# A change to a kernel

A Trainium2 kernel in raw Bass. Each change is traced through the code before it is run; then its result is given, and at the end why.

## The inputs

From the reference program:

~~~python
D_MODEL = 1024
BATCH = 1
SEQ = 128
DEPTH = 1
DEC_BATCH = 1
DEC_SEQ = 512
PAST_LEN = 128
GRID_W = 64
EPS = 1e-6
POOL_WIDTH = 256
POOL_GROUPS = 4
POOL_WINDOWS = (2, 4, 8, 16)
HYENA_WIDTH = 256
HYENA_BANDS = 16
HYENA_EMB = 1 + 2 * HYENA_BANDS
HYENA_FFN = 64
SCONV_WIDTH = 256
NA_HEADS = 8
NA_HEAD_DIM = 64
NA_WIDTH = NA_HEADS * NA_HEAD_DIM
NA_ROWS = 8
NA_COLS = 16
QBLK_COLS = 16
KBLK_COLS = 32
CTX_QBLK = 128
N_BRANCH = 4
IN_WIDTH = POOL_WIDTH + 3 * HYENA_WIDTH + 3 * SCONV_WIDTH + 3 * NA_WIDTH
MOE_GROUPS = 4
MOE_EXPERTS_PER_GROUP = 8
MOE_TOP_K = 2
MOE_D_FF = 256
kernel_name = 'hybrid_dit_step'
~~~

The reference program's inputs, by name, type and shape:

~~~text
x_prompt: float32 [1, 128, 1024]
x_sample: float32 [1, 512, 1024]
cache_k: float32 [1, 1, 128, 8, 64]
cache_v: float32 [1, 1, 128, 8, 64]
c: float32 [1, 1024]
c_ctx: float32 [1024]
w_ada: float32 [1, 1024, 6144]
b_ada: float32 [1, 6144]
norm_mix: float32 [1, 1024]
w_in: float32 [1, 1024, 3328]
w_gate: float32 [1, 1024, 4096]
b_gate: float32 [1, 4096]
pool_w: float32 [1, 4, 64, 64]
pool_scale: float32 [1, 256]
hyena_conv: float32 [1, 3, 768]
hyena_f1: float32 [1, 33, 64]
hyena_fb1: float32 [1, 64]
hyena_f2: float32 [1, 64, 64]
hyena_fb2: float32 [1, 64]
hyena_f3: float32 [1, 64, 256]
hyena_freq: float32 [1, 64]
hyena_decay: float32 [1, 256]
hyena_bias: float32 [1, 256]
sconv_w: float32 [1, 3, 256]
na_rpb: float32 [1, 8, 15, 31]
w_br_a: float32 [1, 256, 1024]
w_br_b: float32 [1, 256, 1024]
w_br_c: float32 [1, 256, 1024]
w_br_d: float32 [1, 512, 1024]
w_out: float32 [1, 1024, 1024]
norm_ffn: float32 [1, 1024]
w_route_group: float32 [1, 1024, 4]
b_route_group: float32 [1, 4]
w_route_exp: float32 [1, 4, 1024, 8]
b_route_exp: float32 [1, 4, 8]
w_e_gate: float32 [1, 4, 8, 1024, 256]
w_e_up: float32 [1, 4, 8, 1024, 256]
w_e_down: float32 [1, 4, 8, 256, 1024]
norm_final: float32 [1024]
~~~

## The kernel

This version passes the check below. Parts that the changes do not touch are left out, as marked.

~~~python
from contextlib import ExitStack
import numpy as np
import concourse.bass as bass
from concourse import mybir
F32 = mybir.dt.float32
U32 = mybir.dt.uint32
I32 = mybir.dt.int32
ALU = mybir.AluOpType
ACT = mybir.ActivationFunctionType
AX = mybir.AxisListType
P = 128
D = 1024
KD = D // P
TC, TL = 128, 512
T = TC + TL
NT = T // P
GRID_W = 64
HEADS, HD = 8, 64
NG, NE, FF = 4, 8, 256
EXPERTS = NG * NE
# ... lines 21 to 34 left out
TAB = 640
CHUNK = [[(64, 128, 1), (0, 64, 4)], [(0, 128, 1), (128, 128, 2)], [(0, 128, 2), (128, 128, 3)],
         [(0, 128, 3), (128, 64, 5)]]
CAP = 64
HD2 = D // 2
BLOCKS = -(-T // CAP)
LIST = BLOCKS * CAP
NPAIR = 2 * T
# ... lines 43 to 45 left out
RANKS = list(range(FIXED))
for _i in range(WIDE - FIXED):
    RANKS += _narrow[3 * _i:3 * _i + 3] + [FIXED + _i]
RANKS += _narrow[3 * (WIDE - FIXED):]
BLOCK = [(pos, b) for pos, rank in enumerate(RANKS) for b in range(2 if rank < WIDE else 1)]
# ... lines 51 to 56 stand in the diff
V_CHUNKS = (11, 12)
CHUNK_OF = {at // P + i: c for c, at in enumerate(CHUNKS) if c < 11 for i in range(2)}
SLOT = {t: n % 8 for n, t in enumerate([2, 3, 4, 5, 6, 7, 8, 9, 10, 11, 12, 13, 0, 1])}
BRANCHES = [(0, 0, 2), (2, 2, 2), (1, 1, 2), (3, 3, 4)]
PAIRS = [4, 6, 8, 10, 12, 0, 14, 16, 18, 20]
HALF = T // 2
# ... lines 63 to 65 left out
    at, out = 0, {}
# ... lines 67 to 71 left out
CB = layout([("ident", P), ("ones", P), ("before", P), ("negdist", NT), ("gid", NG),
             ("eid", NE), ("slot0", EXPERTS), ("pair", 2 * NT), ("invwin", 2), ("edge", 2 * 4 * PAD),
             ("eps", 1), ("thr", BLOCKS - 1), ("blk", 2 * (BLOCKS - 1)), ("iota", NOV), ("half", 1), ("half_", 1), ("place", 2 * CAP), ("key", EXPERTS),
# ... lines 75 to 77 left out
def constants():
    f = np.float32
    blob = np.zeros((P, CB["_"][1]), f)
    def put(name, v):
        blob[:v.shape[0], CB[name][0]:CB[name][1]] = v
# ... lines 83 to 87 left out
    put("negdist", -dist.reshape(NT, P).T)
# ... lines 89 to 91 left out
    put("pair", np.stack([s * T + t * P + i for s in range(2) for t in range(NT)], 1))
# ... lines 93 to 102 left out
    put("eps", np.full((P, 1), EPS))
    put("thr", np.tile(CAP * (np.arange(BLOCKS - 1) + 1.0), (P, 1)))
    e, b = i[:32, None], np.arange(BLOCKS - 1)[None, :] + 1
    put("blk", np.stack([e + 0 * b, e * LIST + b * CAP], 2).reshape(32, -1))
    put("iota", np.tile(np.arange(NOV), (P, 1)))
    put("place", np.tile(np.arange(2 * CAP), (P, 1)))
    put("half_", i[:, None] // CAP)
    put("half", 4.0 * NPAIR + (i[:, None] // CAP))
    first = np.arange(EXPERTS)
    key = (EXPERTS - 1.0 - first) + np.where(first < FIXED, 2.0 ** 20 * (FIXED - first), 0.0)
# ... lines 113 to 116 left out
    def odd_dft(L):
# ... lines 118 to 120 left out
        b = a[L // 2:L // 2 + L].T * 1.0
# ... lines 122 to 138 left out
    def window(block, pieces):
        q = QC * block + i[:, None] % QC
        first = np.clip(q - 8, 0, GRID_W - 16)
# ... lines 142 to 206 left out
RING, HELD = 4, 2
SLOTF = 2048
# ... lines 209 to 226 left out
def build(nc, I, O):
    with ExitStack() as ctx:
        def sb(name, n, parts=P, dt=F32):
            return ctx.enter_context(nc.sbuf_tensor(name, [parts, n], dt))
        def sem(name):
            return ctx.enter_context(nc.semaphore(name))
# ... lines 233 to 238 left out
        ssq, rms, rstd = small[:, 10:15], small[:, 15:20], small[:, 20:25]
# ... lines 240 to 243 left out
        RR = sb("ring_region", (RING + HELD) * SLOTF)
        RY = sb("mixer_region", 6 * T)
        RQ = sb("qkv_region", 12 * T)
        RP = sb("padded_region", 8 * WPAD)
        RD = sb("dft_region", 8 * NBL + 2 * NBC + 6 * TL + 2 * TC)
        RB = sb("bias_region", 1792)
        RH = sb("hyena_region", 8800)
        def c_(name, parts=P):
            return cb[0:parts, CB[name][0]:CB[name][1]]
# ... lines 253 to 264 left out
        x1 = RQ[:, 4 * T:12 * T].rearrange("p (t d) -> p t d", t=NT)
# ... lines 266 to 276 left out
        apart = RH[:, 8192:8704].rearrange("p (h n) -> p h n", h=2)
# ... lines 278 to 282 left out
        merged = RD[:, 0:KD * T].rearrange("p (k t) -> p k t", k=KD)
        UF = RH[:, 0:2560].rearrange("p (t c) -> p t c", t=NT)
        hsp = RH[:, 2560:3072].rearrange("p (i c) -> p i c", i=2)
        tsp = RH[:, 3072:4096].rearrange("p (i c) -> p i c", i=4)
        cvt = RH[:, 2560:2560 + 2 * WPAD].rearrange("p (i t) -> p i t", i=2)
        ysp = RH[:, 4096:6144].rearrange("p (i c) -> p i c", i=8)
        env = RH[:, 4096:4096 + 1280].rearrange("p (t c) -> p t c", t=NT)
        x0 = RH[:, 6144:6144 + 2 * WPAD].rearrange("p (i t) -> p i t", i=2)
        uc = RH[:, 6144 + 2 * WPAD:6144 + 4 * WPAD].rearrange("p (i t) -> p i t", i=2)
        sn = RH[0:64, 6144:6144 + 4 * T].rearrange("p (i t) -> p i t", i=4)
        bias = [RB[:, TAB * h:TAB * (h + 1)] if h < 2 else RH[:, TAB * (h - 2):TAB * (h - 1)] for h in range(HEADS)]
        hb = 6 * TAB
        raw = [RQ[:, 256 * h:256 * (h + 1)] if h < 2 else RH[:, hb + 1536 + 256 * (h % 2):hb + 1792 + 256 * (h % 2)]
               for h in range(HEADS)]
        RW = [RQ[:, 512:512 + TAB], RH[:, hb + 2048:hb + 2048 + TAB]]
        ckr = RH[:, hb:hb + 512]
        cvr = RH[:, hb + 512:hb + 1024]
        ckT = RH[:, hb + 1024:hb + 1536].rearrange("p (j t) -> p j t", j=4)
        s_sb = RP[:, 0:2 * T].rearrange("p (i t) -> p i t", i=2)
        pT = RP[:, 2 * T:2 * T + 6 * P].rearrange("p (i k q) -> p i k q", i=2, k=3)
        vtile = [vrow[:, t, :] for t in range(4)] + [vrow[0:64, 4, :], RP[0:64, 2 * T + 6 * P:2 * T + 6 * P + HEADS * HD]]
        gate = RP[:, 4 * T:6 * T].rearrange("p (i t) -> p i t", i=2)
        gtmp = RP[:, 6 * T:7 * T]
        orow = RP[:, 7 * T:7 * T + P]
        krow = RP[:, 7 * T + P:7 * T + P + 512]
        rowb = RH[:, 0:8 * D].rearrange("p (i d) -> p i d", i=8)
        h2row = RY[:, 0:2 * D].rearrange("p (i d) -> p i d", i=2)
        junk = RY[:, 2 * D:3 * D]
        pwb = ctx.enter_context(nc.sbuf_tensor("pool_w_blocks", [P, 2, P], F32))
        wA = small[:, 0:5]
        wB = small[:, 5:10]
# ... lines 314 to 327 left out
        r5 = [take(5) for _ in range(12)]
# ... lines 329 to 335 left out
        idx = [RB[:, EXPERTS * b:EXPERTS * (b + 1)] for b in range(2)]
        idxo = RB[:, 64:66]
        slotu = RB[:, 70:80]
        idsel = RB[:, 128:448].rearrange("p (n e) -> p n e", e=EXPERTS)
        ranked = RB[:, 448:608].rearrange("p (t e) -> p t e", e=EXPERTS)
        idxT = RB[0:EXPERTS, 1056:1312]
        perm = RB[0:EXPERTS, 736:768]
        keys = RB[0:EXPERTS, 768:800]
        kcol, rank, narrow = RB[0:EXPERTS, 800:801], RB[0:EXPERTS, 801:802], RB[0:EXPERTS, 802:803]
        expert_ids = RB[0:1, 832:864]
# ... lines 346 to 351 stand in the diff
        Tx = [[(held[:, quarter * i:quarter * (i + 1)] if i < 3 else T4s[late]).rearrange("p (k t) -> p k t", k=KD // 2)
               for i in range(4)] for late in range(2)]
        Sx = [[x[:, 512 * i:512 * (i + 1)].rearrange("p (k m) -> p k m", k=KD // 2) for i in range(3)]
              for x in (RQ[:, 2432:2432 + 1536], RP[:, 0:1536])]
# ... lines 356 to 379 left out
            return out
        pair_ps = [ctx.enter_context(nc.psum_tensor(f"pair{i}", [P, 1024], F32)) for i in range(4)]
        rows_d = nc.dram_tensor("mod_rows", [64, P], F32, kind="Internal").ap()
        hid_d = nc.dram_tensor("h2_pairs", [NPAIR, D], F32, kind="Internal").ap()
# ... lines 384 to 389 stand in the diff
        ring_full = [sem(f"ring_full{i}") for i in range(RING + HELD)]
        blob_in, vecs_in, x_in, filt_in, dft_in, cache_in, bias01_in, pw_in, route_in, nfin_in = (
            sem(n) for n in ("blob_in", "vecs_in", "x_in", "filt_in", "dft_in", "cache_in", "bias01_in",
                             "pw_in", "route_in", "nfin_in"))
        rows_out, rows_in, list_init, list_out, places_done, perm_done = (
            sem(n) for n in ("rows_out", "rows_in", "list_init", "list_out", "places_done", "perm_done"))
        rpb_out, cond_in, ada_summed = sem("rpb_out"), sem("cond_in"), sem("modulation_summed")
        win_in, val_out, val_in = sem("window_in"), sem("values_out"), sem("values_in")
        h2_out = [sem(f"h2_out{i}") for i in range(2)]
        bias_in = [sem(f"bias_in{i}") for i in range(2)]
        x_again, kv_out, y_out = sem("x_again"), sem("kv_out"), sem("y_out")
        dve_own, act_own, pool_own = sem("dve_own"), sem("act_own"), sem("pool_own")
        (vec_done, scT_done, ssq_done, rms_done, xn_done, mod1_done, modulated, ident_in, rows_cleared, sin_in, sin_out, env_done, filt_done,
         abs_done, conv_done, u_done, hs_done, ysp_done, ya_pooled, yb_done, yc_done, padded_read, bias_ready01,
         bias_ready, exp_in, exp_out, merged_add, orow_done, mod_done, x1_done, ssq2_done, rms2_done,
         h2a_done, h2_done, gexp_in, gexp_out, mask_done, slots_done, flags_done, sel_done, list_ready) = (
            sem(n) for n in ("vec_done", "scT_done", "ssq_done", "rms_done", "xn_done", "mod1_done", "modulated", "ident_in", "rows_cleared", "sin_in",
# ... lines 407 to 409 left out
                             "x1_done", "ssq2_done", "rms2_done", "h2a_done", "h2_done", "gexp_in", "gexp_out",
# ... lines 411 to 423 left out
        class Own:
            def __init__(self, eng, s):
                self.eng, self.s, self.n = eng, s, 0
            def put(self, ins):
                self.n += 1
                ins.then_inc(self.s, 1)
            def wait(self):
                self.eng.wait_ge(self.s, self.n)
            def link(self, ins):
                self.put(ins)
                self.wait()
        wsets = [(RR[:, 0:4096], RR[:, 4096:5120], RR[:, 5120:6144]),
                 (RR[:, 6144:10240], RR[:, 10240:11264], RR[:, 11264:12288]),
                 (RA[:, 0:4096], RD[:, 0:D], RD[:, D:2 * D]), (RD[:, 2048:6144], RQ[:, 0:D], RQ[:, D:2 * D]),
                 (RH[:, 4096:8192], RA[:, 4096:5120], RY[:, 2816:3840])]
# ... lines 439 to 441 left out
        BUFS = 4
        USES = [len(range(u, NBLK, BUFS)) for u in range(BUFS)]
        xg = [RY[:, HD2 * i:HD2 * (i + 1)] for i in range(BUFS)]
        sil, hid, hidT = ([RY[:, 2 * D + P * (2 * n + i):2 * D + P * (2 * n + i + 1)] for i in range(2)]
                          for n in range(3))
        xgT = [RP[:, 2 * D + HD2 * i:2 * D + HD2 * (i + 1)].rearrange("p (k h b) -> p k h b", k=4, h=2)
               for i in range(2)]
        yg = [RP[:, 3 * D + HD2 * i:3 * D + HD2 * (i + 1)] for i in range(BUFS)]
        w_full = [sem(f"expert_weights{i}") for i in range(SETS)]
        wd_full = [sem(f"expert_second_weights{i}") for i in range(SETS)]
        xg_full = [sem(f"gathered{i}") for i in range(BUFS)]
        y_sent = [sem(f"scattered{i}") for i in range(BUFS)]
        xT_full, xT_free, gu_full, gu_free, dn_full, dn_free, sil_done, ht_full, ht_free, ids_ready = (
            sem(n) for n in ("moe_x_turned", "moe_x_drained", "moe_up_full", "moe_up_free", "moe_down_full",
                             "moe_down_free", "moe_silu_done", "moe_hidden_turned", "moe_hidden_drained",
                             "expert_ids_ready"))
        scatters_done, pool_steps = sem("scatters_done"), sem("pool_steps")
        input_sums, weight_sums, product_kept = (
            sem(n) for n in ("input_sums", "weight_sums", "product_kept"))
        flags_counted, further_turned = sem("further_counted"), sem("further_listed")
        FC_PS, FL_PS = pair_ps[2][:, 2 * P:3 * P], pair_ps[2][:, HD2 + 2 * P:HD2 + 3 * P]
# ... lines 463 to 472 stand in the diff
            return eng.value_load(ovi[0:1, 2 * NOV:2 * NOV + 1].bitcast(I32), min_val=0, max_val=NOV)
        @block.sync
        def _(sp):
            w_in, w_gate, w_out, w_ada = I["w_in"][0], I["w_gate"][0], I["w_out"][0], I["w_ada"][0]
            sp.dma_start(cb[:, 0:P], I["blob"][:, 0:P]).then_inc(ident_in, 16)
            sp.dma_start(cb[:, P:], I["blob"][:, P:]).then_inc(blob_in, 16)
            sp.dma_start(xrow[:, 0, :], I["x_prompt"][0]).then_inc(x_in, 16)
            sp.dma_start(xrow[:, 1:NT, :], I["x_sample"][0].rearrange("(t p) d -> p t d", p=P)).then_inc(x_in, 16)
            for name, _ in LOADS:
                at_slot, _, reader = PLACE[name]
                if reader:
                    computed(sp, reader)
                slot, landed = ring[at_slot], ring_full[at_slot]
                if name[0] in ("branch", "wout"):
                    src = w_out if name[0] == "wout" else [I["w_br_a"], I["w_br_c"], I["w_br_b"], I["w_br_d"]][name[1]][0]
                    at = 2 * P * name[-1]
                    sp.dma_start(slot.rearrange("p (k n) -> p k n", k=2),
                                 src[at:at + 2 * P, :].rearrange("(k p) n -> p k n", p=P)
                                 ).then_inc(landed, 16)
                else:
# ... lines 493 to 496 left out
                    else:
                        src, at = w_gate, D * BRANCHES[name[1]][1] + CW_ * name[2]
                    sp.dma_start(slot.rearrange("p (k n) -> p k n", k=KD),
                                 src[:, at:at + CW_].rearrange("(k p) n -> p k n", p=P)
                                 ).then_inc(landed, 16)
                if name == ("branch", 3, 1):
                    computed(sp, ("O", 4 * NT - 1))
                    sp.wait_ge(kv_out, 32)
                    sp.dma_start(x1[:, 0, :], I["x_prompt"][0]).then_inc(x_again, 16)
                    sp.dma_start(x1[:, 1:NT, :], I["x_sample"][0].rearrange("(t p) d -> p t d", p=P)
# ... lines 507 to 510 left out
            def load_one(dst, src, e, done):
                sp.dma_start(dst, src[e] if isinstance(e, int) else
                             src[bass.ds(e, 1)].rearrange("a p k n -> (a p) k n")).then_inc(done, 16)
            def load_up(e, s, done):
                load_one(wsets[s][0][:, 0], wg, e, done)
                load_one(wsets[s][0][:, 1], wu, e, done)
            def load_down(e, s, done):
                for f in range(2):
                    src = wd[e][:, f, :] if isinstance(e, int) else wd[bass.ds(e, 1)].rearrange("a p k n -> (a p) k n")[:, f, :]
                    sp.dma_start(wsets[s][2][f], src).then_inc(done, 16)
# ... lines 521 to 523 left out
            computed(sp, ("out", NT - 1))
            for pos in range(FIXED):
                load_expert(pos, pos)
            computed(sp, ("route", NT - 1))
            sp.wait_ge(h2_done, NT)
            def expert_at(pos):
                return sp.value_load(expert_ids[0:1, pos:pos + 1].bitcast(I32), min_val=0, max_val=EXPERTS - 1)
            sp.wait_ge(ids_ready, 1)
# ... lines 532 to 534 left out
            for pos in range(SETS, EXPERTS):
                e = expert_at(pos)
                sp.wait_ge(gu_full, END[pos - SETS] + 1)
                load_up(e, pos % SETS, w_full[pos % SETS])
                if pos > SETS:
                    sp.wait_ge(dn_full, END[pos - 1 - SETS] + 1)
                    load_down(before, (pos - 1) % SETS, wd_full[(pos - 1) % SETS])
                before = e
            sp.wait_ge(dn_full, END[EXPERTS - 1 - SETS] + 1)
            load_down(before, (EXPERTS - 1) % SETS, wd_full[(EXPERTS - 1) % SETS])
            n = n_further(sp)
            sp.wait_ge(dn_full, NBLK)
            with sp.If(n > 0):
                with sp.Fori(0, n) as i:
                    sp.wait_ge(dn_full, NBLK + i)
                    e = sp.value_load(ovi[0:1, bass.ds(i, 1)].bitcast(I32), min_val=0, max_val=EXPERTS - 1)
                    load_up(e, 0, ov_w)
# ... lines 552 to 560 stand in the diff
                sp.dma_start(dst, x1[:, t, :]).then_inc(y_out, 16)
            sp.wait_ge(y_out, 16 * NT)
            sp.wait_ge(kv_out, 32)
        @block.gpsimd
        def _(pool):
            own = Own(pool, pool_own)
            own.put(pool.memset(vrows[0], 0.0))
            own.put(pool.memset(pwb[:], 0.0))
# ... lines 569 to 594 left out
            pool.dma_start(rpb_d, bass.AP(I["rpb"].tensor, RPB_PAD + RPB_C // 2 - 8,
# ... lines 596 to 600 left out
            def load_bias(h, done):
                for r in range(GR):
                    at = h * RPB_R + RPB_R // 2 - r
                    pool.dma_start(raw[h][QC * r:QC * (r + 1), :].rearrange("p (k c) -> p k c", k=GR),
                                   rpb_d[at:at + GR].rearrange("k q c -> q k c")).then_inc(done, 16)
            def mask_bias(h):
                at = 0
                for n, (c, wide) in enumerate([(0, 32), (8, 8), (16, 16), (0, 16), (16, 8)]):
                    m = 1 if wide < 32 else 2
                    w = wide // m
                    ins = pool.tensor_tensor(
                        *(x[:, at:at + GR * wide].rearrange("p (s r c) -> p r s c", s=m, r=GR) if n == 0 else
                          x[:, at:at + GR * wide].rearrange("p (r c) -> p r c", r=GR) for x in (bias[h], RW[int(h > 1)])),
# ... lines 614 to 652 left out
            def mod_rows():
                computed(pool, ("O", 4 * NT - 1))
                drained(pool, ("rows",))
                pool.dma_start(rows_d, junk[0:64, 0:P]).then_inc(rows_out, 16)
                pool.wait_ge(rows_out, 16)
                rv = rows_d.rearrange("(i k) c -> i (k c)", k=KD)
                for i in range(8):
                    pool.dma_start(rowb[:, i, :], rv[i].partition_broadcast(P)).then_inc(rows_in, 16)
# ... lines 661 to 676 left out
            for t in range(NT):
# ... lines 678 to 681 left out
                pool.tensor_tensor(h2row[:, t % 2, :], h2row[:, t % 2, :], rowb[:, 6 + k, :], ALU.add
                                   ).then_inc(h2_done, 1)
                pool.wait_ge(h2_done, t + 1)
                for s in range(2):
                    pool.dma_start(hid_d[s * T + t * P:s * T + (t + 1) * P, :], h2row[:, t % 2, :]
                                   ).then_inc(h2_out[t % 2], 16)
            pool.dma_start(fin_n, I["norm_final"].partition_broadcast(P)).then_inc(nfin_in, 16)
            for t in range(NT):
                computed(pool, ("hT", t))
            hid_rows = hid_d.rearrange("n (h d) -> (n h) d", h=2)
            out_rows = out_d.rearrange("n (h d) -> (n h) d", h=2)
# ... lines 693 to 698 stand in the diff
            def rows_of(n):
                pos, b = BLOCK[n]
                return idx[b].bitcast(U32)[:, pos:pos + 1]
            drained(pool, ("perm",))
            pool.wait_ge(h2_out[0], 32 * 3)
# ... lines 704 to 713 stand in the diff
                    pool.wait_ge(slots_done, 1)
                    pool.wait_ge(list_init, 16)
                for i in range(2 * (n - LATE), 2 * (n - LATE) + 2):
                    if 0 <= i < 2 * NT:
                        pool.indirect_dma_start(
                            list_d, bass.IndirectOffsetOnAxis(ap=slotu[:, i:i + 1].bitcast(U32), axis=0),
                            c_("pair")[:, i:i + 1], None).then_inc(list_out, 16)
            def step_over():
                pool.sem_inc(pool_steps, 1)
            pool.wait_ge(list_out, 32 * NT)
            n = n_further(pool)
            for u in range(BUFS):
                pool.wait_ge(y_sent[u], 16 * USES[u])
            pool.wait_ge(xg_full[0], 16 * USES[0])
            with pool.If(n > 0):
                with pool.Fori(0, n) as i:
                    at = pool.value_load(ovi[0:1, bass.ds(i + NOV, 1)].bitcast(I32), min_val=0,
                                         max_val=EXPERTS * LIST - CAP)
                    for h in range(2):
                        pool.dma_start(idxo[CAP * h:CAP * (h + 1), 0:1], list_d[bass.ds(at, CAP), :]
                                       ).then_inc(ov_idx_in, 16)
# ... lines 735 to 749 stand in the diff
            act.dma_start(vrows[1][0:8, :], I["c_ctx"].rearrange("(r c) -> r c", c=P)).then_inc(cond_in, 16)
            act.dma_start(vrows[1][8:16, :], I["c"][0].rearrange("(r c) -> r c", c=P)).then_inc(cond_in, 16)
            def squares():
                act.wait_ge(x_in, 32)
                for t in range(NT):
                    own.put(act.activation(RA[:, D * t:D * (t + 1)], xrow[:, t, :], ACT.Square,
                                           accum_out=ssq[:, t:t + 1]))
                own.wait()
                act.activation(rms, ssq, ACT.Sqrt, bias=c_("eps"), scale=1.0 / D).then_inc(rms_done, 1)
            def p_tile(t):
                st = ("p", t)
                if t - t % 2 in PAIRS:
                    if t in PAIRS:
# ... lines 763 to 766 left out
                        act.activation(kept[late(t)][0], ps(st)[:, 0:HALF], ACT.Copy).then_inc(product_kept, 1)
# ... lines 768 to 770 left out
                own.put(act.activation(pt[:, s, CPAD:CPAD + TC], ps(st)[:, W0:W0 + TC], ACT.Copy))
                frees(act.activation(pt[:, s, LPAD:LPAD + TL], ps(st)[:, W0 + TC:1024], ACT.Copy), st)
            for st in STEPS:
# ... lines 774 to 777 left out
                elif k == "vec":
                    computed(act, st)
                    n = CV["_"][1]
                    frees(act.activation(colv[:, 0:n], ps(st)[:, 0:n], ACT.Copy), st)
                    squares()
                elif k == "ada":
# ... lines 784 to 787 left out
                    own.put(act.activation(ada_row(c)[0:2], ps(st)[0:2, 0:512], ACT.Copy))
                    frees(act.activation(ada_row(c)[64:66], ps(st)[64:66, 0:512], ACT.Copy), st)
                elif k == "xT" and st[1] % 2:
                    t = st[1]
                    computed(act, st)
                    frees(act.activation(hT[:, :, P * t:P * (t + 1)], ps(st)[:, :].rearrange("p (k t) -> p k t", k=KD),
                                         ACT.Copy), st)
# ... lines 795 to 798 left out
                elif k == "f3" and st[1] == 0:
                    act.wait_ge(filt_in, 80)
                    for t in range(NT):
                        act.activation(env[:, t, :], decay, ACT.Exp, scale=c_("negdist")[:, t:t + 1]
# ... lines 803 to 805 left out
                elif k == "uT":
                    computed(act, st)
                    c = st[1]
                    frees(act.activation(UF[:, :, P * c:P * (c + 1)],
                                         ps(st)[:, W0:1024].rearrange("p (t c) -> p t c", t=NT), ACT.Copy), st)
                elif k == "dft":
# ... lines 812 to 817 left out
                    act.activation(hsp[0:m], ps(st)[0:m].rearrange("p (i c) -> p i c", i=2)[:, :, 256:512], ACT.Copy
                                   ).then_inc(hs_done, 1)
                elif k == "pw":
                    computed(act, st)
                    j = st[1]
                    frees(act.activation(yT[:, j, :], ps(st)[:, W0:1024], ACT.Copy,
                                         scale=v_("pool_scale")[:, j:j + 1]), st)
                elif k == "v":
                    computed(act, st)
                    frees(act.activation(vrow[:, st[1], :], ps(st)[:, 0:512], ACT.Copy), st)
                elif k == "krow":
                    computed(act, st)
                    act.wait_ge(padded_read, 1)
                    frees(act.activation(krow, ps(st)[:, 0:512], ACT.Copy), st)
                elif k == "ckT":
                    computed(act, st)
                    frees(act.activation(ckT.rearrange("p j t -> p (j t)"), ps(st)[:, 0:512], ACT.Copy), st)
                elif k == "S":
# ... lines 836 to 839 left out
                    act.activation(s_sb[:, m % 2, 0:w], s_sb[:, m % 2, 0:w], ACT.Exp,
                                   bias=negmax[:, m % 2:m % 2 + 1], accum_out=expsum[:, m % 2:m % 2 + 1]
                                   ).then_inc(exp_out, 1)
                elif k == "PT":
# ... lines 844 to 849 left out
                    frees(act.activation(pT[:, m % 2, 0:w, :].rearrange("p k q -> p (k q)"), ps(st)[:, 0:w * P],
                                         ACT.Copy), st)
                elif k == "OT":
                    computed(act, st)
                    n = st[1]
                    frees(act.activation(qT[:, n // NT, P * (n % NT):P * (n % NT + 1)], ps(st)[:, 0:P], ACT.Copy), st)
                elif k == "gate":
# ... lines 857 to 864 left out
                    frees(act.activation(gate[:, n % 2, :], ps(st)[:, W0:1024], ACT.Sigmoid,
                                         bias=v_("b_gate")[:, KD * g + dj:KD * g + dj + 1]), st)
                elif k == "out":
                    t = st[1]
                    act.wait_ge(x1_done, t + 1)
                    own.link(act.activation(junk, x1[:, t, :], ACT.Square, accum_out=ssq[:, t:t + 1]))
                    act.activation(rms[:, t:t + 1], ssq[:, t:t + 1], ACT.Sqrt, bias=c_("eps"), scale=1.0 / D
                                   ).then_inc(ssq2_done, 1)
                elif k == "hT":
                    t = st[1]
                    computed(act, st)
                    frees(act.activation(hT[:, :, P * t:P * (t + 1)],
                                         ps(st)[:, :].rearrange("p (k t) -> p k t", k=KD), ACT.Copy), st)
                elif k == "pos":
# ... lines 879 to 884 stand in the diff
                    act.wait_ge(gu_full, n - 1)
                act.activation(xgT[u].rearrange("p k h b -> p (k h b)"), MX[u], ACT.Copy).then_inc(xT_free, 1)
            def silu(n, u):
                act.wait_ge(gu_full, n + 1)
# ... lines 889 to 892 left out
            for n in range(NBLK):
                silu(n, n % 2)
                if n + 1 < NBLK:
                    turned(n + 1, (n + 1) % 2)
            n = n_further(act)
            with act.If(n > 0):
# ... lines 899 to 915 stand in the diff
            link, put = own.link, own.put
# ... lines 917 to 922 stand in the diff
                for t in range(NT):
                    ts(xrow[:, t, :], xrow[:, t, :], rstd[:, t:t + 1], None, ALU.mult).then_inc(xn_done, 1)
            def conv3(dst, src, w):
                n = WPAD - 2 * PAD
                link(ts(dst[:, PAD:PAD + n], src[:, PAD - 1:PAD - 1 + n], w[0], None, ALU.mult))
                link(stt(dst[:, PAD:PAD + n], src[:, PAD:PAD + n], w[1], dst[:, PAD:PAD + n], ALU.mult, ALU.add))
                return stt(dst[:, PAD:PAD + n], src[:, PAD + 1:PAD + 1 + n], w[2], dst[:, PAD:PAD + n], ALU.mult,
# ... lines 930 to 932 left out
            def sine_argument(n, st):
# ... lines 934 to 942 left out
                link(ts(q, q, magic, None, ALU.subtract))
# ... lines 944 to 946 left out
                for c in (c1, c2, c3):
                    link(stt(x, q, -c, x, ALU.mult, ALU.add))
# ... lines 949 to 963 left out
            def short_conv(c):
# ... lines 965 to 970 left out
                for s, d in enumerate((yT[:, 4 + c, 0:TC], yT[:, 4 + c, TC:T])):
                    tt(d, both(bg)[s], both(cg)[s], ALU.mult).then_inc(yc_done, 1)
            def pool_mixer(j):
# ... lines 974 to 978 left out
                half = slice(64, P)
                link(tt(A[:, 1:WPAD], u[:, 0:WPAD - 1], u[:, 1:WPAD], ALU.add))
                if j == 0:
                    link(tt(B[half, 2:WPAD - 1], A[half, 1:WPAD - 2], A[half, 3:WPAD], ALU.add))
                    link(dve.tensor_copy(A[half, 8:WPAD - 8], B[half, 8:WPAD - 8]))
                else:
                    link(tt(B[:, 2:WPAD - 1], A[:, 1:WPAD - 2], A[:, 3:WPAD], ALU.add))
                    link(tt(A[:, 4:WPAD - 3], B[:, 2:WPAD - 5], B[:, 6:WPAD - 1], ALU.add))
                    link(tt(B[half, 8:WPAD - 7], A[half, 4:WPAD - 11], A[half, 12:WPAD - 3], ALU.add))
                    link(dve.tensor_copy(A[half, 8:WPAD - 8], B[half, 8:WPAD - 8]))
                e = c_("edge").rearrange("p (j s c) -> p j s c", j=2, s=4)
                for s, at in enumerate((CPAD, CPAD + TC - PAD, LPAD, LPAD + TL - PAD)):
                    put(tt(A[:, at:at + PAD], A[:, at:at + PAD], e[:, j, s, :], ALU.mult))
                own.wait()
                for s, d in enumerate((pooled[:, j, 0:TC], pooled[:, j, TC:T])):
                    stt(d, both(A)[s], c_("invwin")[:, j:j + 1], both(u)[s], ALU.mult, ALU.subtract
                        ).then_inc(ya_pooled, 1)
            def sum_weights(t):
# ... lines 997 to 1005 left out
                tt(S4, A12, S2, ALU.subtract).then_inc(weight_sums, 1)
            def spread(t, h, a, b):
# ... lines 1008 to 1011 left out
                own.wait()
# ... lines 1013 to 1055 left out
            def hyena_out(c):
# ... lines 1057 to 1064 left out
                own.wait()
# ... lines 1066 to 1113 left out
            def sum_half(c, h):
# ... lines 1115 to 1120 left out
                for kt in range(KD):
                    for kind in range(2):
                        if kt == 0:
                            own.wait()
                            put(ts(sums[kind], w[:, 0, :], sc[:, kind, 0:1], None, ALU.mult))
                        else:
                            dve.wait_ge(dve_own, own.n - 1)
                            put(stt(sums[kind], w[:, kt, :], sc[:, kind, kt:kt + 1], sums[kind], ALU.mult, ALU.add))
                own.wait()
                dve.sem_inc(ada_summed, 1)
# ... lines 1131 to 1147 left out
            for st in STEPS:
# ... lines 1149 to 1151 left out
                elif k == "f3":
# ... lines 1153 to 1160 left out
                    stt(env[:, ts_:ts_ + n, :], f, -1.0, f, ALU.mult, ALU.max).then_inc(abs_done, 1)
# ... lines 1162 to 1166 left out
                elif k == "adaT":
                    ada_columns(st)
                    if st[1] == 3:
# ... lines 1170 to 1184 left out
                        tt(T3, B22, B12, ALU.subtract).then_inc(input_sums, 1)
                        tt(T4, B21, T2, ALU.subtract).then_inc(input_sums, 1)
# ... lines 1187 to 1220 left out
                elif k == "v" and st[1] == 0:
# ... lines 1222 to 1224 left out
                    tt(T4, B21, T2, ALU.subtract).then_inc(input_sums, 1)
# ... lines 1226 to 1236 left out
                elif k == "rows":
# ... lines 1238 to 1240 left out
                    for kind in range(2):
                        put(dve.tensor_copy(mv[:, kind, :], col(5, kind)))
                        put(dve.tensor_copy(mv[:, 2 + kind, :], col(2, kind)))
                        put(stt(mv[:, 4 + kind, :], col(4, kind), 1.0, v_("norm_ffn"), ALU.add, ALU.mult))
                        put(dve.tensor_copy(mv[:, 6 + kind, :], col(3, kind)))
                    own.wait()
                    dve.sem_inc(mod_done, 1)
                    computed(dve, st)
                    frees(dve.tensor_copy(junk[0:64, 0:P], ps(st)[0:64, 0:P]), st)
                elif k == "out":
                    t = st[1]
                    kind = 0 if t == 0 else 1
# ... lines 1253 to 1261 left out
                    frees(tt(tmp, ps(st)[:, :], rowb[:, 2 + kind, :], ALU.mult), st)
                    drained(dve, st)
                    tt(x1[:, t, :], x1[:, t, :], tmp, ALU.add).then_inc(x1_done, 1)
                    dve.wait_ge(x1_done, t + 1)
                    dve.wait_ge(ssq2_done, t + 1)
                    link(dve.reciprocal(rstd[:, t:t + 1], rms[:, t:t + 1]))
                    stt(tmp, x1[:, t, :], rstd[:, t:t + 1], rowb[:, 4 + kind, :], ALU.mult, ALU.mult
# ... lines 1269 to 1274 left out
                elif k == "count":
# ... lines 1276 to 1278 left out
                    def first_max(vals, top, n, ids, scratch, out):
                        link(dve.tensor_reduce(top, vals, AX.X, ALU.max))
                        link(tt(out, vals, top.unsqueeze(2).to_broadcast([P, NT, n]), ALU.is_equal))
                        idb = ids.unsqueeze(1).to_broadcast([P, NT, n])
                        link(tt(scratch, out, idb, ALU.mult))
                        link(dve.tensor_reduce(r5[11], scratch, AX.X, ALU.min))
                        link(tt(out, r5[11].unsqueeze(2).to_broadcast([P, NT, n]), idb, ALU.is_equal))
                    first_max(gl, r5[0], NG, c_("gid"), gx[0], gx[2])
                    link(tt(gx[0], gl, r5[0].unsqueeze(2).to_broadcast([P, NT, NG]), ALU.subtract))
                    for t in range(NT):
                        put(tt(m32[:, t], el[:, t], gx[2][:, t, :].unsqueeze(2).to_broadcast([P, NG, NE]), ALU.mult))
                    own.wait()
# ... lines 1291 to 1293 left out
                    first_max(ex[0], r5[1], NE, c_("eid"), ex[4], ex[1])
                    link(stt(ex[3], ex[1], -3e38, ex[0], ALU.mult, ALU.add))
                    first_max(ex[3], r5[2], NE, c_("eid"), ex[4], ex[2])
                    tt(r5[3], r5[2], r5[1], ALU.subtract).then_inc(gexp_in, 1)
                    for t in range(NT):
                        g = gx[2][:, t, :].unsqueeze(2).to_broadcast([P, NG, NE])
                        put(tt(selA[:, t], ex[1][:, t, :].unsqueeze(1).to_broadcast([P, NG, NE]), g, ALU.mult))
                        put(tt(selB[:, t], ex[2][:, t, :].unsqueeze(1).to_broadcast([P, NG, NE]), g, ALU.mult))
                    own.wait()
# ... lines 1303 to 1307 left out
                    link(tt(cum[:, 3], cum[:, 2], m[:, 2], ALU.add))
                    link(tt(cum[:, 4], cum[:, 3], m[:, 3], ALU.add))
                    tt(cum[:, 5], cum[:, 4], m[:, 4], ALU.add).then_inc(mask_done, 1)
                    dve.wait_ge(gexp_out, 1)
                    link(dve.tensor_reduce(r5[5], gx[1], AX.X, ALU.add))
# ... lines 1313 to 1319 stand in the diff
                    put(stt(keys, ps(st)[0:32, 32:64], float(EXPERTS), c_("key", 32), ALU.mult, ALU.add))
                    frees(tt(fl5[0:32, 0:nb], ps(st)[0:32, 0:1].to_broadcast([32, nb]), c_("thr", 32), ALU.is_gt), st)
                    own.wait()
                    link(ts(keys, keys, kcol, None, ALU.is_gt))
                    link(dve.tensor_reduce(rank, keys, AX.X, ALU.add))
                    ts(perm, c_("ranks", 32), rank, None, ALU.is_equal).then_inc(perm_done, 1)
                    put(ts(narrow, rank, WIDE - 0.5, None, ALU.is_gt))
                    for s, sel in enumerate((selA, selB)):
                        ids = c_("pair")[:, NT * s:NT * (s + 1)].unsqueeze(2).to_broadcast([P, NT, EXPERTS])
                        to = idsel[:, NT * s:NT * (s + 1), :]
                        sel3 = sel.rearrange("p t g e -> p t (g e)")
                        link(ts(to, ids, -2.0 * NPAIR, None, ALU.add))
                        put(tt(to, to, sel3, ALU.mult))
                elif k == "pos":
# ... lines 1334 to 1336 left out
                    dve.sem_inc(ids_ready, 1)
# ... lines 1338 to 1344 left out
                    for n in range(2 * NT):
                        put(ts(atplace[:, n, :], c_("place"), rankf[:, n:n + 1], None, ALU.is_equal))
                    own.wait()
                    dve.sem_inc(places_done, 1)
# ... lines 1349 to 1351 left out
                elif k == "blocks":
                    computed(dve, st)
                    for b in range(2):
                        ins = dve.tensor_copy(idxT[:, P * b:P * (b + 1)].rearrange("e (h j) -> e h j", h=2),
                                              ps(st)[0:EXPERTS, CAP * b:CAP * (b + 1)].unsqueeze(1)
                                              .to_broadcast([EXPERTS, 2, CAP]))
                        if b == 0:
                            put(ins)
                    own.wait()
                    frees(ins, st)
                elif k == "perm":
                    computed(dve, st)
                    for b in range(2):
                        ins = ts(idx[b].bitcast(U32), ps(st)[:, EXPERTS * b:EXPERTS * (b + 1)], 2.0, c_("half"),
                                 ALU.mult, ALU.add)
                        if b == 0:
# ... lines 1368 to 1373 stand in the diff
                link(stt(cnt[0:32, 1:2], FC_PS[0:32, 0:1], -1.0, narrow, ALU.add, ALU.add))
                put(dve.tensor_copy(ovr[0:1, 2 * NOV:2 * NOV + 1], FC_PS[0:1, 8:9]))
                for b in range(nb):
                    link(ts(ovs[0:32, NOV * b:NOV * (b + 1)], c_("iota", 32), float(b), cnt[0:32, 1:2],
                            ALU.subtract, ALU.is_equal))
# ... lines 1379 to 1384 left out
            def pair_slots():
                for s, sel in enumerate((selA, selB)):
                    sel3 = sel.rearrange("p t g e -> p t (g e)")
                    link(tt(ranked, sel3, c_("slot0").unsqueeze(1).to_broadcast([P, NT, EXPERTS]), ALU.mult))
                    link(dve.tensor_reduce(slotf[:, NT * s:NT * (s + 1)], ranked, AX.X, ALU.add))
                link(tt(slotf, slotf, rankf, ALU.add))
                dve.tensor_copy(slotu.bitcast(U32), slotf).then_inc(slots_done, 1)
# ... lines 1392 to 1394 left out
                    dve.wait_ge(ht_full, n - 1)
                tt(hid[u], MG[u][:, P:2 * P], sil[u], ALU.mult).then_inc(gu_free, 1)
            def hidden_turned(n, u):
                dve.wait_ge(ht_full, n + 1)
# ... lines 1399 to 1413 stand in the diff
                elif n == LATE - 2:
# ... lines 1415 to 1421 stand in the diff
                    dve.wait_ge(ov_idx_in, i * 32 + 32)
                    ts(idxo[:, 1:2].bitcast(U32), idxo[:, 0:1], 2.0, c_("half_"), ALU.mult, ALU.add
# ... lines 1424 to 1442 stand in the diff
        @block.tensor
        def _(pe):
            mm = pe.matmul
            def wide(ps_, lhsT, rhs, start, stop, m=P):
                mm(ps_[0:m, W0:W0 + TC], lhsT, rhs[:, 0:TC], start=start, stop=stop)
                return mm(ps_[0:m, W0 + TC:1024], lhsT, rhs[:, TC:T], start=start, stop=stop)
# ... lines 1449 to 1481 left out
            for n, st in enumerate(STEPS):
# ... lines 1483 to 1504 left out
                elif k == "nrm":
                    pe.wait_ge(abs_done, 2)
                    for c in range(2):
                        for kind, tl in enumerate(((0,), (1, 2, 3, 4))):
                            for t in tl:
                                ins = mm(p_[:, 2 * c + kind:2 * c + kind + 1], env[:, t, P * c:P * (c + 1)],
                                         c_("ones")[:, 0:1], start=(t == tl[0]), stop=(t == tl[-1]))
# ... lines 1512 to 1665 left out
                elif k == "hT":
                    t = st[1]
                    pe.wait_ge(h2_done, t + 1)
# ... lines 1669 to 1703 left out
            def count_further():
                pe.wait_ge(flags_done, 1)
                mm(FC_PS[0:32, 0:1], c_("before")[0:32, 0:32], cnt[0:32, 0:1], start=True, stop=True)
                mm(FC_PS[0:1, 8:9], cnt[0:32, 0:1], c_("ones")[0:32, 0:1], start=True, stop=True).then_inc(flags_counted, 1)
# ... lines 1708 to 1738 left out
            def down(n, u, s, arrived, weights, freed):
                pe.wait_ge(arrived, weights)
                pe.wait_ge(ht_free, n + 1)
                if not isinstance(freed, int) or freed > 0:
                    pe.wait_ge(dn_free, freed)
# ... lines 1744 to 1796 left out
~~~

## The check

Each version is built for the chip and then run in the instruction-level simulator with its race detector on. The run must end, and the outputs must be finite and agree with the reference within bounds. A version can fail by a data race, a semaphore race, a deadlock, NaN or inf, wrong values, a read of memory that it has not written, or a refusal by the build. The simulator fills memory that was never written with NaN and refuses most reads of bytes that still belong to an earlier tile.

## Change 1, to the kernel above

~~~diff
--- before.py
+++ after.py
@@ -51,6 +51,7 @@
 NBLK = len(BLOCK)
 END = {pos: n for n, (pos, b) in enumerate(BLOCK)}
 LATE = 4
+WBUFS = 8
 W0 = 384
 CW_ = 256
 CHUNKS = [256, 512, 768, 1024, 1280, 1536, 0, 1792, 2048, 2304, 2560, 2816, 3072]
@@ -346,6 +347,10 @@
         cum = RB[:, 864:1056].rearrange("p (t e) -> p t e", e=EXPERTS)
         atplace = RP[:, 3 * D:3 * D + 2 * NT * 2 * CAP].rearrange("p (n j) -> p n j", j=2 * CAP)
         fin_n = RH[:, 2 * D:3 * D]
+        mod_latent, mod_more = RH[:, 3 * D:3 * D + HD2], RH[:, 3 * D + HD2:4 * D]
+        mod_of = [RH[:, HD2 * i:HD2 * (i + 1)] for i in range(2)]
+        wpair = RB[:, 1568:1608].rearrange("p (n h c) -> p n h c", h=2, c=2)
+        wrow = [RB[:, 1608 + 2 * i:1610 + 2 * i] for i in range(WBUFS + 1)]
         held = RR[:, RING * SLOTF:(RING + HELD) * SLOTF]
         quarter = KD // 2 * HALF
         T4s = [RQ[:, 1152:1152 + quarter], RP[:, 2560:2560 + quarter]]
@@ -384,6 +389,7 @@
         out_d = nc.dram_tensor("moe_pairs", [NPAIR, D], F32, kind="Internal").ap()
         rpb_d = nc.dram_tensor("rpb_by_column", [HEADS * RPB_R, QC, 2 * QC], F32, kind="Internal").ap()
         val_d = nc.dram_tensor("latent_values", [TL, HEADS * HD], F32, kind="Internal").ap()
+        weight_d = nc.dram_tensor("pair_weights", [2 * NPAIR, 2], F32, kind="Internal").ap()
         list_d = nc.dram_tensor("slot_lists", [EXPERTS * LIST, 1], F32, kind="Internal").ap()
         psum_full = [sem(f"psum_full{i}") for i in range(4)]
         psum_free = [sem(f"psum_free{i}") for i in range(4)]
@@ -463,10 +469,12 @@
         ov_idx_in, ov_idx_ready = sem("further_idx_in"), sem("further_idx_ready")
         ov_w = sem("further_weights")
         MX, MG, MH, MD = ([pair_ps[n][:, HD2 * i:HD2 * (i + 1)] for i in range(2)] for n in range(4))
-        fin_d = [RR[:, 2 * D * i:2 * D * (i + 1)].rearrange("p (s d) -> p s d", s=2) for i in range(NT)]
+        fin_d = [RR[:, D * i:D * (i + 1)] for i in range(NT)]
         fin_in = [sem(f"pair_rows_in{t}") for t in range(NT)]
-        fin_first, fin_sum, fin_g2, fin_sq, fin_rms, fin_done = (
-            sem(f"final_{n}") for n in ("first", "sum", "g2", "x2", "rms", "done"))
+        fin_added = [sem(f"first_rows_added{t}") for t in range(NT)]
+        fin_sq, fin_rms, fin_done = (sem(f"final_{n}") for n in ("x2", "rms", "done"))
+        weights_ready, weights_out = sem("pair_weights_ready"), sem("pair_weights_out")
+        wrow_full = [sem(f"row_weights{i}") for i in range(WBUFS + 1)]
         block = ctx.enter_context(nc.Block())
         def n_further(eng):
             eng.wait_ge(list_ready, 1)
@@ -552,9 +560,7 @@
                     load_down(e, 0, ov_w)
             sp.wait_ge(scatters_done, 1)
             for t in range(NT):
-                for s in range(2):
-                    sp.dma_start(fin_d[t][:, s, :], out_d[s * T + t * P:s * T + (t + 1) * P, :]
-                                 ).then_inc(fin_in[t], 16)
+                sp.dma_start(fin_d[t], out_d[T + t * P:T + (t + 1) * P, :]).then_inc(fin_in[t], 16)
             for t in range(NT):
                 sp.wait_ge(fin_done, t + 1)
                 dst = O[0][0] if t == 0 else O[1][0][(t - 1) * P:t * P, :]
@@ -693,6 +699,9 @@
             def gather(b, idx_ap):
                 pool.indirect_dma_start(xg[b], None, hid_rows, bass.IndirectOffsetOnAxis(ap=idx_ap, axis=0),
                                         bounds_check=2 * NPAIR - 1, oob_is_err=False).then_inc(xg_full[b], 16)
+            def gather_weights(b, idx_ap):
+                pool.indirect_dma_start(wrow[b], None, weight_d, bass.IndirectOffsetOnAxis(ap=idx_ap, axis=0),
+                                        bounds_check=2 * NPAIR - 1, oob_is_err=False).then_inc(wrow_full[b], 16)
             def scatter(b, idx_ap):
                 pool.indirect_dma_start(out_rows, bass.IndirectOffsetOnAxis(ap=idx_ap, axis=0), yg[b], None,
                                         bounds_check=2 * NPAIR - 1, oob_is_err=False).then_inc(y_sent[b], 16)
@@ -704,10 +713,14 @@
             pool.wait_ge(h2_out[1], 32 * 2)
             for n in range(BUFS):
                 gather(n, rows_of(n))
+            pool.wait_ge(weights_out, 16)
+            for n in range(BUFS):
+                gather_weights(n, rows_of(n))
             for n in range(NBLK):
                 if n + BUFS < NBLK:
                     pool.wait_ge(xT_full, n + 1)
                     gather(n % BUFS, rows_of(n + BUFS))
+                    gather_weights((n + BUFS) % WBUFS, rows_of(n + BUFS))
                 pool.wait_ge(dn_free, n + 1)
                 scatter(n % BUFS, rows_of(n))
                 if n == LATE:
@@ -735,15 +748,14 @@
                     pool.wait_ge(ov_idx_ready, i + 1)
                     step_over()
                     gather(0, idxo[:, 1:2].bitcast(U32))
+                    gather_weights(WBUFS, idxo[:, 1:2].bitcast(U32))
                     pool.wait_ge(dn_free, i + (NBLK + 1))
                     step_over()
                     scatter(0, idxo[:, 1:2].bitcast(U32))
                     pool.wait_ge(y_sent[0], i * 16 + 16 * (USES[0] + 1))
             pool.sem_inc(scatters_done, 1)
             for t in range(NT):
-                a = fin_d[t][:, 0, :]
-                pool.wait_ge(fin_sum, t + 1)
-                pool.tensor_tensor(a, a, rowb[:, min(t, 1), :], ALU.mult).then_inc(fin_g2, 1)
+                pool.dma_start(x1[:, t, :], out_d[t * P:(t + 1) * P, :], accum_op=ALU.add).then_inc(fin_added[t], 16)
         @block.scalar
         def _(act):
             own = Own(act, act_own)
@@ -879,6 +891,8 @@
                     act.wait_ge(gexp_in, 1)
                     act.activation(gx[1], gx[0], ACT.Exp)
                     act.activation(r5[4], r5[3], ACT.Exp).then_inc(gexp_out, 1)
+                    act.wait_ge(weights_ready, 1)
+                    act.dma_start(weight_d.rearrange("(n p h) c -> p n h c", p=P, h=2), wpair).then_inc(weights_out, 16)
             def turned(n, u):
                 act.wait_ge(xT_full, n + 1)
                 if not isinstance(n, int) or n >= 2:
@@ -899,17 +913,11 @@
                 with act.Fori(0, n) as i:
                     turned(i + NBLK, 0)
                     silu(i + NBLK, 0)
-            for n in range(NT + 2):
-                if n < NT:
-                    a = fin_d[n][:, 0, :]
-                    act.wait_ge(fin_in[n], 32)
-                    act.activation(a, a, ACT.Copy, scale=wA[:, n:n + 1]).then_inc(fin_first, 1)
-                if n >= 2:
-                    t = n - 2
-                    act.wait_ge(fin_sq, t + 1)
-                    own.link(act.activation(junk, x1[:, t, :], ACT.Square, accum_out=ssq[:, t:t + 1]))
-                    act.activation(rms[:, t:t + 1], ssq[:, t:t + 1], ACT.Sqrt, bias=c_("eps"), scale=1.0 / D
-                                   ).then_inc(fin_rms, 1)
+            for t in range(NT):
+                act.wait_ge(fin_sq, t + 1)
+                own.link(act.activation(junk, x1[:, t, :], ACT.Square, accum_out=ssq[:, t:t + 1]))
+                act.activation(rms[:, t:t + 1], ssq[:, t:t + 1], ACT.Sqrt, bias=c_("eps"), scale=1.0 / D
+                               ).then_inc(fin_rms, 1)
         @block.vector
         def _(dve):
             own = Own(dve, dve_own)
@@ -917,6 +925,8 @@
             ts, tt, stt = dve.tensor_scalar, dve.tensor_tensor, dve.scalar_tensor_tensor
             dve.memset(RD[:, 0:1024], 0.0).then_inc(rows_cleared, 1)
             put(dve.memset(RP[:, :], 0.0))
+            link(dve.memset(RB[:, 1568:1608 + 2 * (WBUFS + 1)], 0.0))
+            put(dve.memset(wpair.rearrange("p (s t) h c -> p s t h c", t=NT)[:, :, 0, :, 1], 1.0))
             def normalise():
                 dve.wait_ge(rms_done, 1)
                 link(dve.reciprocal(rstd, rms))
@@ -1313,7 +1323,10 @@
                     link(ts(r5[6], r5[4], 1.0, None, ALU.add))
                     link(tt(r5[7], r5[5], r5[6], ALU.mult))
                     link(dve.reciprocal(wA, r5[7]))
-                    put(tt(wB, wA, r5[4], ALU.mult))
+                    link(tt(wB, wA, r5[4], ALU.mult))
+                    put(dve.tensor_copy(wpair[:, 0:NT, :, 0], wA.unsqueeze(2).to_broadcast([P, NT, 2])))
+                    link(dve.tensor_copy(wpair[:, NT:2 * NT, :, 0], wB.unsqueeze(2).to_broadcast([P, NT, 2])))
+                    dve.sem_inc(weights_ready, 1)
                     computed(dve, st)
                     nb = BLOCKS - 1
                     put(stt(kcol, ps(st)[0:32, 0:1], float(EXPERTS), c_("keycol", 32), ALU.mult, ALU.add))
@@ -1368,6 +1381,12 @@
                             put(ins)
                     own.wait()
                     frees(ins, st)
+            dve.wait_ge(h2_done, NT)
+            for h in range(2):
+                at, half = slice(CAP * h, CAP * (h + 1)), slice(HD2 * h, HD2 * (h + 1))
+                put(dve.tensor_copy(mod_latent[at], rowb[at, 1, half]))
+                put(tt(mod_more[at], rowb[at, 0, half], rowb[at, 1, half], ALU.subtract))
+            own.wait()
             def count_further():
                 dve.wait_ge(flags_counted, 1)
                 nb = BLOCKS - 1
@@ -1399,15 +1418,19 @@
                 if not isinstance(n, int) or n >= 2:
                     dve.wait_ge(dn_full, n - 1)
                 dve.tensor_copy(hidT[u], MH[u][:, 0:P]).then_inc(ht_free, 1)
-            def result(n, b, u, sent):
+            def result(n, b, u, sent, w, weighed):
+                dve.wait_ge(wrow_full[w], weighed)
+                link(stt(mod_of[u], mod_more, wrow[w][:, 1:2], mod_latent, ALU.mult, ALU.add))
                 dve.wait_ge(dn_full, n + 1)
                 if not isinstance(sent, int) or sent:
                     dve.wait_ge(y_sent[b], sent)
-                dve.tensor_copy(yg[b], MD[u]).then_inc(dn_free, 1)
+                stt(yg[b], MD[u], wrow[w][:, 0:1], mod_of[u], ALU.mult, ALU.mult).then_inc(dn_free, 1)
+            def result_of(n):
+                result(n, n % BUFS, n % 2, 16 * (n // BUFS), n % WBUFS, 16 * (n // WBUFS + 1))
             for n in range(NBLK):
                 hidden(n, n % 2)
                 if n:
-                    result(n - 1, (n - 1) % BUFS, (n - 1) % 2, 16 * ((n - 1) // BUFS))
+                    result_of(n - 1)
                 hidden_turned(n, n % 2)
                 if n == LATE - 3:
                     count_further()
@@ -1415,7 +1438,7 @@
                     list_further()
                 elif n == LATE - 1:
                     pair_slots()
-            result(NBLK - 1, (NBLK - 1) % BUFS, (NBLK - 1) % 2, 16 * ((NBLK - 1) // BUFS))
+            result_of(NBLK - 1)
             n = n_further(dve)
             with dve.If(n > 0):
                 with dve.Fori(0, n) as i:
@@ -1424,19 +1447,15 @@
                        ).then_inc(ov_idx_ready, 1)
                     hidden(i + NBLK, 0)
                     hidden_turned(i + NBLK, 0)
-                    result(i + NBLK, 0, 0, i * 16 + 16 * USES[0])
+                    result(i + NBLK, 0, 0, i * 16 + 16 * USES[0], WBUFS, i * 16 + 16)
             dve.wait_ge(nfin_in, 16)
-            for n in range(NT + 2):
+            for n in range(NT + 1):
                 if n < NT:
-                    a, b = fin_d[n][:, 0, :], fin_d[n][:, 1, :]
-                    dve.wait_ge(fin_first, n + 1)
-                    stt(a, b, wB[:, n:n + 1], a, ALU.mult, ALU.add).then_inc(fin_sum, 1)
-                if 0 <= n - 1 < NT:
+                    dve.wait_ge(fin_added[n], 16)
+                    dve.wait_ge(fin_in[n], 16)
+                    tt(x1[:, n, :], x1[:, n, :], fin_d[n], ALU.add).then_inc(fin_sq, 1)
+                if n:
                     t = n - 1
-                    dve.wait_ge(fin_g2, t + 1)
-                    tt(x1[:, t, :], x1[:, t, :], fin_d[t][:, 0, :], ALU.add).then_inc(fin_sq, 1)
-                if n >= 2:
-                    t = n - 2
                     dve.wait_ge(fin_rms, t + 1)
                     link(dve.reciprocal(rstd[:, t:t + 1], rms[:, t:t + 1]))
                     stt(x1[:, t, :], x1[:, t, :], rstd[:, t:t + 1], fin_n, ALU.mult, ALU.mult).then_inc(fin_done, 1)
~~~

### Trace

1. The diff in order.
- `WBUFS = 8`.
- New views: `mod_latent`/`mod_more` are RH columns 3072:3584 and 3584:4096, `mod_of` is RH 0:1024, `wpair` is RB 1568:1608, and nine `wrow` are RB 1608:1626.
- `weight_d` is DRAM [2*NPAIR, 2].
- `fin_d` shrinks to RR 0:5120. The semaphores `fin_added`, `weights_ready`, `weights_out` and `wrow_full` come; first/sum/g2 go.
- SP loads only the second rows.
- Pool gets `gather_weights` in the prologue, the block loop and the further loop, and an accumulating DMA into x1.
- ACT sends `wpair` to DRAM and loses the first scaling.
- DVE gets two memsets, weight copies, the mod setup, a weighted `result` and a shorter tail.

2. Sizes. `wpair` has 2*NT*2*2 = 40 columns, so 1568:1608 fits. `wrow[8]` is 1624:1626, and RB has 1792. The printed RB views end at 1312 (`idxT`) and the bias tables at 1280. Lines 314 to 327, 329 to 335 and 356 to 379 are left out, so a hidden view above 1568 cannot be excluded; no printed line shows one. `fin_d[4]` ends at 5120 of 12288.

3. Do the weight rows match the indices? The pair id is s*T + t*P + p, which is n*128 + p with n = s*NT + t. The store uses `"(n p h) c -> p n h c"`, so half h of that pair is row 2*id + h. The index is 2*(id - 2*NPAIR) + 4*NPAIR + partition//64 = 2*id + h. An empty slot yields 4*NPAIR + h, above 2*NPAIR-1, and is skipped. The skipped `wrow` entry holds the memset's 0 or an old finite weight, and its scatter is skipped too. Shapes [P, 5, 2] agree in both copies. The flag memset picks t = 0 of both s, which is the prompt tile. The indices match.

4. Who orders `wpair`? The early `link(dve.memset(RB[:, 1568:...` finishes before the flag memset. At count, `link(tt(wB...))` precedes the copies. The second copy's link waits for the full own count, including the first copy. Only then does `sem_inc(weights_ready, 1)` issue, so although a sequencer increment is no completion signal by itself, it follows a completed wait here. ACT waits for 1, then stores. Pool waits `weights_out` 16 before gathering, and the whole DMA has landed at 16. That chain also orders the `wrow` memset before the gathers.

5. Can ACT and DVE lock? ACT sends `gexp_out`, then waits for `weights_ready`. DVE needs only `gexp_out`, then its own arithmetic, and increments before `computed(dve, st)`. No ACT work is needed in between. Pool's `weights_out` wait precedes block 0's scatter, while `xT` work goes on from xg; no cycle forms.

6. `wrow` reuse. Blocks 0 to 3 use slots 0 to 3. At Pool trip n = 0, block 4 goes to slot 4, unused. At trip 4, block 8 goes to slot 0; Pool has passed `dn_free` 4 in trip 3, so result(3) and result(0) are complete. At the last such trip, n = NBLK-5, the previous user is block NBLK-9, likewise finished. The wait is 16*(n//8+1): block 0 waits 16, block 8 waits 32. The second DMA on a slot is issued after DVE passed the first wait, by `dn_free`, so increments of two DMAs in flight cannot mix.

7. Further loop. Slot 8 has its own semaphore; trip i waits 16*i+16. `idxo[:, 1:2]` is read by `gather_weights`, and DVE rewrites it only after result(i), which waited for that gather. Pool waits `dn_free` each trip before gathering again. This closes.

8. The modulation rows. `mv[:, kind]` copies `col(5, kind)`, so rowb 0 and 1 are the FFN gates for prompt and latent, and `mod_rows` loads them. DVE waits `h2_done` NT. The broadcast DMAs share `rows_in`; its wait lines are left out, but DVE already uses rowb 2 and up from the same set. `mod_latent` and `mod_more` overlay rowb 3, whose last printed reader is DVE's `rowb[:, 2 + kind, :]` before `x1_done`. `mod_of` overlays rowb 0, which is read by `mod_more` before `own.wait()`. Pool's old read of rowb 0/1 at the end is removed. `fin_n` (2048:3072) and set 4 (4096:8192) do not touch these. Partitions 0:64 get columns 0:512 and 64:128 get 512:1024, which is how yg rows are halved. Weight * MD * (latent + flag*(prompt-latent)) equals the old gated sum after the pair is added.

9. Is rewriting `mod_of[u]` safe? result(n-2) ends in an `stt` that reads it and increments `dn_free`, not DVE's own count; result(n) writes it. No wait of result(n) before the write is seen to cover that increment. Both instructions are on VectorE, and the Trainium skill gives that queue as strict FIFO and says the next operation does not start until the pipe empties. Its warning concerns a read after a write, whereas this is a write after a read. Moreover hidden(n-1), hidden(n) and other work stand between. The RAW in the pair itself, writing `mod_of` then reading it, is closed by `link`. The order holds through `hidden(n)`, which increments `gu_free`; the PE waits for that before it increments `ht_full`, and `hidden_turned(n)` waits for `ht_full` n+1 before result(n).

10. Operands of the new `stt`: one PSUM input, one [P,1] SBUF scalar and one SBUF tensor, all fp32 from partition 0. The setup's two SBUF inputs share a start partition. `dn_full` still precedes the MD read, and `y_sent` the yg write.

11. The tail. Pool reaches the accumulating DMAs after waiting 16*USES[u] on every `y_sent` and, in the further loop, after each scatter. The accumulate is issued from GpSimd, as the Trainium skill's DMA page requires, and has fp32 on both sides. x1's earlier writer and readers finished: DVE's add via `x1_done`, ACT's Square via `ssq2_done`, DVE's `stt` before `h2_done`. Nothing else touches the same x1 tile until `fin_added[n]` is 16; one DMA uses each such semaphore. SP's load overlays expert weights in RR only after `scatters_done`, which follows all `dn_free`, hence all PE reads.

12. DVE tail by hand: n = 0 adds tile 0; n = 1 adds tile 1 and finishes tile 0 after `fin_rms` 1; n = 5 only finishes tile 4. ACT waits for `fin_sq` 1 to 5 and sends `fin_rms` 1 to 5. DVE produces `fin_sq` n+1 before waiting for `fin_rms` n, so no lock. ACT's `junk` writes follow the last PE read of that area and are linked among themselves. `fin_done` reaches 5 for SP, and `fin_sq` has no leftover waiter from the removed blocks.

13. Weighing: no printed line yields a certain fault. What remains open is hidden use of RB 1568:1626 or RH 3072:4096, and how the check views the same-engine rewrite in step 9. The riskiest new access is the accumulate into x1 beside the adds; it is closed by `dve.wait_ge(fin_added[n], 16)` and the `y_sent` waits before it. The forecast is a pass.

Verdict before the run: it passes the check (chance of passing: 77 in 100).

### Result

The version deadlocked.

~~~text
DeadlockException: Deadlock detected!
simulate(): machine quiescent with 15 timeline(s) still parked — deadlock:
  Core 0: DVE waits for an instruction of its own.
  The program has branches, so an instruction said to be still to come may never run.
  Core 0: DVE is stuck at I-5172 (TensorScalarPtr, kernel.py:1461): dve_own (Sem143) is 688 and must be >= 689. DVE I-5177 (Reciprocal, kernel.py:1460) would add 1, but comes 3 instructions after this wait, on the same engine; 3 more instructions would add to it.
  Core 0: SP is stuck at I-931 (DMACopy, kernel.py:567): final_done (Sem237) is 0 and must be >= 1. DVE I-5172 (Ten
~~~

## Trying a fix

DVE stands at the final `TensorScalarPtr`, I-5172, with `dve_own` at 688 against 689. SP's 0 against 1 on `final_done` follows from that; the message is cut there. `Own.put` adds to `n` while the kernel is built. Change 1 puts `link(stt(mod_of[u], ...` into `result`, which is also called inside `dve.If(n > 0)` and `dve.Fori(0, n)`. That call adds one to `own.n`, yet the instruction increments once per trip. With no trip the tail's `link(dve.reciprocal(...` demands one too many, exactly the gap. With several trips the fixed wait would not order the later ones. The repair needs a trip-numbered wait outside `dve_own`. `weights_ready` serves without another semaphore: its base is 1, and ACT's wait precedes the loop. The other printed calls of `link` are outside runtime branches.

~~~diff
--- before.py
+++ after.py
@@ -1419,7 +1419,12 @@
                     dve.wait_ge(dn_full, n - 1)
                 dve.tensor_copy(hidT[u], MH[u][:, 0:P]).then_inc(ht_free, 1)
-            def result(n, b, u, sent, w, weighed):
+            def result(n, b, u, sent, w, weighed, made=None):
                 dve.wait_ge(wrow_full[w], weighed)
-                link(stt(mod_of[u], mod_more, wrow[w][:, 1:2], mod_latent, ALU.mult, ALU.add))
+                ins = stt(mod_of[u], mod_more, wrow[w][:, 1:2], mod_latent, ALU.mult, ALU.add)
+                if made is None:
+                    link(ins)
+                else:
+                    ins.then_inc(weights_ready, 1)
+                    dve.wait_ge(weights_ready, made)
                 dve.wait_ge(dn_full, n + 1)
                 if not isinstance(sent, int) or sent:
@@ -1448,5 +1453,5 @@
                     hidden(i + NBLK, 0)
                     hidden_turned(i + NBLK, 0)
-                    result(i + NBLK, 0, 0, i * 16 + 16 * USES[0], WBUFS, i * 16 + 16)
+                    result(i + NBLK, 0, 0, i * 16 + 16 * USES[0], WBUFS, i * 16 + 16, i + 2)
             dve.wait_ge(nfin_in, 16)
             for n in range(NT + 1):
~~~

Build count and run count of `dve_own` now agree whether the branch runs or not. Trip i raises `weights_ready` from i + 1 to i + 2 and waits for that value, so each `mod_of` write precedes its read. ACT's wait for 1 is ordered before the loop through `weights_out` and `wrow_full`. The risks left are one more register-valued wait in the DVE loop and a fault in the tail that the deadlock hid; both look small. Chance of passing: 88 in 100.

The patched version passed the check.

The run confirms that the deadlock is gone; the patched version was not run on a chip. I-5172, called final in the try, is not the last of the tail: it is the first of five, for tile 0, since four `reciprocal` increments are still to come. The failing run fits zero trips, so with the same inputs the target `i + 2` was likely not exercised, and its order rests on the code. The patch cures the fault. It gives up no overlap and no part of the change, but `weights_ready` now carries two meanings: weights prepared, and a trip's modulation written.

## Why change 1 failed

The code of `Own` decides the case: `self.n` counts traced calls, while its semaphore counts instructions that ran. The two agree only where each traced call runs exactly once. Before the change `result` ended in `dve.tensor_copy(yg[b], MD[u]).then_inc(dn_free, 1)` and did not touch `own`. The waits for its increments took their targets from `i`.

A chip would hang too on such inputs, since the target is fixed in the program and the semaphore is short by one.

The trace in hindsight. Step 12 went wrong: "so no lock". It checked `fin_sq` against `fin_rms` but never compared the tail `link`'s target with what `dve_own` could hold. Step 7 walked the further loop for `wrow_full`, `idxo` and `dn_free`, and left out the new `link` inside `result`.

Step 9's "closed by `link`" is also false inside the loop: from the second trip the wait is already met and does not cover that trip's write of `mod_of`. No run showed this. Step 9 also overstated VectorE's drain: the Trainium skill's VectorE page says a next operation that is not held starts earlier, so the drain alone does not close the rewrite. It also misplaced `hidden(n-1)`, which comes before `result(n-2)`; `hidden(n)` stands between the two results, and `hidden(n+1)` too where that block exists. Step 13 therefore found no certain fault where zero trips give one.

To carry over. When a helper that counts increments in Python is newly called inside a runtime `If` or `Fori`, compute its next wait after the block for zero trips, one trip and two trips. A wait inside the loop for an increment that each trip makes needs a target that grows with the loop index, unless the semaphore is brought back to its starting value in each trip. A wait for something done once before the loop may keep a fixed target.
